# A change to a kernel

A Trainium2 kernel in raw Bass. Each change is traced through the code before it is run; then its result is given, and at the end why.

## The inputs

From the reference program:

~~~python
D_MODEL = 1024
BATCH = 1
SEQ = 512
DEPTH = 2
N_MIXERS = 2
N_POOL_LAYERS = (DEPTH + 1) // 2
N_MLA_LAYERS = DEPTH // 2
POOL_WINDOWS = (2, 4, 8, 16)
N_POOL_GROUPS = len(POOL_WINDOWS)
POOL_GROUP = D_MODEL // N_POOL_GROUPS
N_HEADS = D_MODEL // 128
QK_NOPE_DIM = 128
QK_ROPE_DIM = 64
V_HEAD_DIM = 128
Q_LORA_RANK = 3 * D_MODEL // 8
KV_LORA_RANK = D_MODEL // 8
QK_HEAD_DIM = QK_NOPE_DIM + QK_ROPE_DIM
ROPE_THETA = 10000.0
Q_BLOCK = 128
D_FF = ((8 * D_MODEL // 3 + 255) // 256) * 256
RMS_EPS = 1e-6
DEPTH_2 = 1
N_MIXERS_2 = 4
QBLOCK = 128
NORM_EPS = 1e-6
NEG_BIG = -1e30
F32 = jnp.float32
DA_HEADS = 8
DA_HEAD_DIM = 64
DA_IN_WIDTH = 3 * DA_HEADS * 2 * DA_HEAD_DIM
NSA_HEADS = 16
NSA_KV_GROUPS = 2
NSA_HEAD_DIM = 64
NSA_QBLOCK = 64
CMP_BLOCK = 32
CMP_STRIDE = 16
CMP_HIDDEN = 256
SEL_BLOCK = 64
N_SELECT = 8
WINDOW = 512
NSA_IN_WIDTH = NSA_HEADS * NSA_HEAD_DIM + 6 * NSA_KV_GROUPS * NSA_HEAD_DIM + 3 * NSA_HEADS
GDN_HEADS = 8
GDN_HEAD_DIM = 128
def setup_inputs(seed=0):
    out = dict(first_inputs(seed))
    for name, value in second_inputs(seed + 1).items():
        if name != "x":
            out[name + "_2"] = value
    return out
def setup_inputs(seed=0):
    import zlib
    import numpy as np
    out = dict(_drawn_inputs(seed))
    spreads = {}
    factors = {'mla_q_norm': 8.0,
     'mla_kv_norm': 6.359,
     'norm_ffn_2': 3.616,
     'da_q_norm_2': 3.797,
     'da_k_norm_2': 3.41,
     'da_subln_2': 3.66,
     'moe_b_group_2': 4.746,
     'moe_b_router_2': 7.007}
    for name, (base, spread) in spreads.items():
        noise = np.random.default_rng([zlib.crc32(name.encode()), seed]).standard_normal(out[name].shape)
        drawn = base * np.exp(spread * noise) if base else spread * noise
        out[name] = jnp.asarray(drawn.astype(out[name].dtype))
    for name, factor in factors.items():
        out[name] = (out[name] * factor).astype(out[name].dtype)
    return out
~~~

## The kernel

This version passes the check below. Parts that the changes do not touch are left out, as marked.

~~~python
from contextlib import ExitStack
from dataclasses import dataclass
import numpy as np
import concourse.bass as bass
from concourse import mybir
F32 = mybir.dt.float32
F32R = mybir.dt.float32r
I32 = mybir.dt.int32
U32 = mybir.dt.uint32
ALU = mybir.AluOpType
ACT = mybir.ActivationFunctionType
AX_X = mybir.AxisListType.X
P = 128
S = 512
T = S // P
D = 1024
C = D // P
# ... lines 18 to 20 left out
UNIT = 2048
SLOTS = 2
POOL_WINDOWS = (2, 4, 8, 16)
H = 8
# ... lines 25 to 27 left out
MLA_SCALE = 192.0 ** -0.5
ROPE_THETA = 10000.0
NEG = -1e30
# ... lines 31 to 38 left out
ROUNDS = S // P
U_POOL = 0
U_FFN0 = 1
FFN_UNITS = 3 * FC // 2
U_MLA = U_FFN0 + FFN_UNITS
U_MLA_OUT = U_MLA + 7
U_FFN1 = U_MLA + 11
U_DA = U_FFN1 + FFN_UNITS
U_DA_OUT = U_DA + 12
# ... lines 48 to 54 stand in the diff
    _at += _width
CONST_WIDTH = _at
BAND_WIDTH = 4 * (P + P + 16)
GAIN_COLS = {}
_at = 0
for _name, _width in (("mix0", C), ("ffn0", C), ("mix1", C), ("ffn1", C), ("mix2", C), ("moe", C),
                      ("q_lora", 3), ("kv_lora", 1), ("da_q", 1), ("da_k", 1), ("da_sub", 1)):
    GAIN_COLS[_name] = (_at, _width)
    _at += _width
GAIN_WIDTH = _at
@dataclass
class NormSems:
# ... lines 67 to 72 left out
    turned: object
# ... lines 74 to 79 left out
def down_unit(n):
    return 6 * n + 6 if n < E - 1 else 6 * n + 4
def constants():
    p = np.arange(P)
    out = np.zeros((P, CONST_WIDTH), np.float32)
    def put(name, value):
# ... lines 86 to 93 stand in the diff
    put("iota", np.broadcast_to(p[None, :], (P, P)))
    inv = np.float32(1.0) / np.float32(ROPE_THETA) ** (np.arange(0, ROPE, 2, dtype=np.float32) / np.float32(ROPE))
    put("inv_freq", inv[None, :])
    put("token1", p[:, None] + P * (np.arange(2 * T)[None, :] % T) + 1)
    put("priority", (G - np.arange(G))[None, :])
    put("turns", P * np.arange(ROUNDS + 1)[None, :])
    put("nobody", S + 1 + p[:, None])
    band = np.zeros((P, BAND_WIDTH), np.float32)
    for g, win in enumerate(POOL_WINDOWS):
        t, s = p[:, None], p[None, :]
        inside = (s - win < t) & (t <= s)
        first = np.where(inside, 1.0 / np.minimum(s + 1, win), 0.0) - (s == t)
        rest = np.where(inside, 1.0 / win, 0.0) - (s == t)
        s = np.arange(16)[None, :]
# ... lines 108 to 112 left out
def build_program(nc, stream, experts, x, positions, gains, rows, lams, router, consts, band, out, moe_rows):
    ctx = ExitStack()
    with ctx:
        def sb(name, shape, dt=F32, where=None):
            return (where or ctx).enter_context(nc.sbuf_tensor(name, shape, dt))
# ... lines 118 to 120 left out
        def sem(name):
            stage_sems.append(nc.alloc_semaphore(name))
            return stage_sems[-1]
        def recycle():
            nc.clear_and_free_semaphores(list(stage_sems))
            stage_sems.clear()
            nc.all_engine_barrier()
        PS = ctx.enter_context(nc.psum_tensor("PS", [P, 8, 512], F32))
# ... lines 129 to 136 stand in the diff
        AH = sb("AH", [P, C, S], F32R)
        AL = sb("AL", [P, C, S], F32R)
        wctx = ctx.enter_context(ExitStack())
        raw = sb("raw", [P, SLOTS, UNIT], where=wctx)
        WH = sb("WH", [P, SLOTS, UNIT], F32R, where=wctx)
        WL = sb("WL", [P, SLOTS, UNIT], F32R, where=wctx)
        def const(name):
            a, w = CONST_COLS[name]
            return cst[:, a:a + w]
# ... lines 146 to 148 left out
        ident = const("ident")
# ... lines 150 to 155 left out
        def load_unit(sp, u, turn=0):
# ... lines 157 to 159 left out
            src = stream[u, :, :] if isinstance(turn, int) else stream[bass.ds(v, 1), :, :].rearrange("a p n -> p (a n)")
            sp.dma_start(raw[:, u % SLOTS, :], src).then_inc(unit_landed[u % SLOTS], 16)
        def split_hi(act, u, turn=0):
            act.wait_ge(unit_landed[u % SLOTS], 16 * (u // SLOTS + 1) + 16 * turn)
            if u >= SLOTS:
                act.wait_ge(unit_used, u - SLOTS + 1 + SLOTS * turn)
            act.activation(WH[:, u % SLOTS, :], raw[:, u % SLOTS, :], ACT.Copy).then_inc(unit_hi, 1)
        def split_lo(dve, u, turn=0):
            dve.wait_ge(unit_hi, u + 1 + SLOTS * turn)
            dve.tensor_tensor(WL[:, u % SLOTS, :], raw[:, u % SLOTS, :], WH[:, u % SLOTS, :].bitcast(F32),
                              ALU.subtract).then_inc(unit_lo, 1)
# ... lines 171 to 174 left out
        def invert_root(block, tag, before_act, before_dve):
            meaned = sem(tag + "meaned")
            rooted = sem(tag + "rooted")
            inverted = sem(tag + "inverted")
            @block.scalar
            def _(act):
                before_act(act)
                act.wait_ge(meaned, 1)
                act.activation(rstd[:, 4:8], rstd[:, 0:4], ACT.Sqrt).then_inc(rooted, 1)
            @block.vector
            def _(dve):
                before_dve(dve)
                dve.tensor_scalar(rstd[:, 0:4], rstd[:, 0:4], 1.0 / D, EPS, ALU.mult, ALU.add).then_inc(meaned, 1)
                dve.wait_ge(rooted, 1)
                dve.reciprocal(rstd[:, 0:4], rstd[:, 4:8]).then_inc(inverted, 1)
                dve.wait_ge(inverted, 1)
        def normalize(block, tag, xs, gain_name=None, split=(), junk=None, tile_here=None,
# ... lines 192 to 197 left out
            turned = sem(tag + "turned")
            hi = sem(tag + "hi")
            lo = sem(tag + "lo")
            def squares_act(act):
                if junk is not None:
                    for n, t in enumerate(act_tiles):
# ... lines 204 to 206 left out
                        act.activation(junk[:, n % 2, :], X[:, t, :], ACT.Square,
                                       accum_out=rstd[:, t:t + 1]).then_inc(squared_a, 1)
# ... lines 209 to 219 left out
            def _(act):
                if meanwhile:
                    meanwhile[0](act)
                for u in split:
                    split_hi(act, u)
                if gain_name:
                    for c in range(C):
                        act.wait_ge(turned, c + 1)
                        act.activation(out_hi[:, c, :], PS[:, c, :], ACT.Copy,
                                       scale=gain_col(gain_name, c)).then_inc(hi, 1)
# ... lines 230 to 243 left out
            def _(pe):
                if gain_name:
                    for t in range(T):
                        pe.wait_ge(scaled, t + 1)
                        for c in range(C):
                            mm = pe.transpose(PS[:, c, t * P:(t + 1) * P], xs[:, t, c * P:(c + 1) * P], ident)
                            if t == T - 1:
                                mm.then_inc(turned, 1)
            return scaled, turned, lo
        def square_tile(act, b, n, t, junk=None):
            act.wait_ge(b.added, n + 1)
            if junk is None:
                junk = PS[:, 2 * t:2 * t + 2, :].rearrange("p a n -> p (a n)")
# ... lines 257 to 291 left out
        def pool_and_first_swiglu():
# ... lines 293 to 298 left out
            copied = sem("constants_copied")
# ... lines 300 to 306 left out
            mixed = sem("pool_mixed")
            b = norm_sems("n0")
            f = norm_sems("n1")
            with ExitStack() as tmp, nc.Block() as block:
# ... lines 311 to 321 left out
                def _(sp):
                    for t in range(T):
                        sp.dma_start(X[:, t, :], x[t * P:(t + 1) * P, :]).then_inc(tile_here[t], 16)
                    sp.dma_start(bands[:, :], band[:, :]).then_inc(tables_here, 16)
                    load_unit(sp, 0)
                    sp.dma_start(scale_row[:, :], rows[0:1, :].broadcast_to([P, D])).then_inc(row_here, 16)
                    load_unit(sp, 1)
                    sp.dma_start(cst[:, :], consts[:, :]).then_inc(consts_here, 16)
                    sp.dma_start(ffn_row[:, :], rows[3:4, :].broadcast_to([P, D])).then_inc(ffn_row_here, 16)
                    load_unit(sp, 2)
                    sp.dma_start(final_row[:, :], rows[1:2, :].broadcast_to([P, D])).then_inc(final_row_here, 16)
                @block.scalar
                def _(act):
                    act.dma_start(gain[:, :], gains[:, :]).then_inc(gains_here, 16)
                    act.wait_ge(gains_here, 16)
                    act.activation(spare[:, 0:1], gain[:, 0:1], ACT.Square).then_inc(copied, 1)
                    act.wait_ge(copied, 1)
                    act.activation(spare[:, 1:2], spare[:, 0:1], ACT.Sqrt).then_inc(copied, 1)
# ... lines 340 to 344 left out
                    def pooled_hi(t):
                        act.wait_ge(pooled, t + 1)
                        act.activation(AH[:, :, t * P:(t + 1) * P], tile_banks(t), ACT.Copy).then_inc(p_hi, 1)
                    pooled_hi(0)
                    act.wait_ge(w_scaled, 1)
                    for c in range(C):
                        w = slice(c * 256, (c + 1) * 256)
                        act.activation(WH[:, 0, w], raw[:, 0, w], ACT.Copy,
                                       scale=gain_col("mix0", c)).then_inc(unit_hi if c == C - 1 else w_hi, 1)
# ... lines 354 to 370 left out
                def _(dve):
# ... lines 372 to 383 left out
                    dve.tensor_tensor(w4, w4, scale_row[:, :].rearrange("p (g d) -> p g d", g=4).unsqueeze(2)
                                      .broadcast_to([P, 4, 2, 256]), ALU.mult).then_inc(w_scaled, 1)
# ... lines 386 to 398 left out
                    def add(t):
                        if t < T - 1:
                            dve.wait_ge(mixed, t + 1)
# ... lines 402 to 416 left out
                    tile_lo(dve, f, 1, 1)
                    add(3)
                    mean_tile(dve, f, 3, 3)
                    gain_tile(dve, f, 3, 3, rows_g, ffn_row)
                    split_lo(dve, 2)
# ... lines 422 to 429 stand in the diff
                    dve.tensor_scalar(gain[:, a:a + 1], gain[:, a:a + 1], 1.0 - LAMBDA_INIT, None,
                                      ALU.mult).then_inc(copied, 1)
                @block.tensor
                def _(pe):
                    pe.wait_ge(warmed, 1)
# ... lines 435 to 437 left out
                    for t in range(T):
                        pe.wait_ge(scaled, t + 1)
                        for c in range(C):
                            g = c // 2
                            acc = PS[:, 2 * t + c // 4, (c % 4) * P:(c % 4 + 1) * P]
# ... lines 443 to 450 left out
                    for t in range(T):
# ... lines 452 to 459 left out
                        mm.then_inc(mixed if t < T - 1 else unit_used, 1)
# ... lines 461 to 465 left out
        def square_sums(act, added, summed, junk, tiles):
            for n, t in enumerate(tiles):
# ... lines 468 to 470 left out
                act.activation(junk[:, n % 2, :], X[:, t, :], ACT.Square,
                               accum_out=rstd[:, t:t + 1]).then_inc(summed, 1)
# ... lines 473 to 499 left out
        def swiglu(block, tag, u0, silu, FH, FL, entered, meanwhile):
# ... lines 501 to 511 left out
            def _(act):
                act.sem_inc(gate_free, 2)
            @block.vector
            def _(dve):
                dve.sem_inc(up_free, 2)
                dve.sem_inc(h_lo, 1)
            @block.sync
            def _(sp):
                with nc.sync.Fori(0, n) as i:
                    for k in range(2):
                        load_unit(sp, u0 + 2 + k, i)
                for u in range(u0 + 2 * n + 2, u0 + FFN_UNITS + 2):
                    load_unit(sp, u)
            @block.tensor
            def _(pe):
                def pair(part, k, tokens):
# ... lines 528 to 533 left out
                for half in range(2):
                    tokens = slice(half * 256, half * 256 + 256)
                    pe.wait_ge(entered.lo, 2 * half + 2)
# ... lines 537 to 601 left out
        def mla_down(CTH, CTL, KR, rot, xs):
# ... lines 603 to 624 left out
            with ExitStack() as tmp, nc.Block() as block:
# ... lines 626 to 637 left out
                def _(sp):
                    sp.dma_start(pos[:, :], positions[:, :]).then_inc(rope_in, 16)
                    for u in range(U_MLA + 2, U_MLA + 5):
                        load_unit(sp, u)
                @block.tensor
                def _(pe):
# ... lines 644 to 674 left out
                    for t in range(T):
                        pe.wait_ge(scaled, 2 * (t + 1))
                        for c in range(4):
                            mm = pe.transpose(PS[:, 4 + c, t * P:(t + 1) * P], dn[:, t, c * P:(c + 1) * P], ident)
                            if t == T - 1:
                                mm.then_inc(turned, 1)
# ... lines 681 to 684 left out
                    mm.then_inc(turned, 1)
                @block.scalar
                def _(act):
# ... lines 688 to 690 left out
                    for t in range(T):
                        act.wait_ge(main_made, t + 1)
                        act.activation(dn[:, t, 0:Q_LORA], PS[:, t, 0:Q_LORA], ACT.Square,
                                       accum_out=sc[:, t:t + 1]).then_inc(squared, 1)
                        act.activation(dn[:, t, Q_LORA:512], PS[:, t, Q_LORA:512], ACT.Square,
                                       accum_out=sc[:, 4 + t:5 + t]).then_inc(squared, 1)
                    act.wait_ge(meaned, 2)
                    act.activation(sc[:, 8:16], sc[:, 0:8], ACT.Sqrt).then_inc(rooted, 1)
                    act.wait_ge(unit_used, U_MLA + 3)
                    act.activation(krt[0:ROPE, :], PS[0:ROPE, 4, :], ACT.Copy).then_inc(rope_made, 1)
                    act.wait_ge(rope_made, 2)
                    act.activation(kr[:, :, :, :].rearrange("p t a n -> p (t a n)"), PS[:, 5, 0:T * ROPE],
                                   ACT.Copy).then_inc(kr_copied, 1)
                    split_hi(act, U_MLA + 3)
                    for c in range(4):
                        act.wait_ge(turned, c + 1)
                        act.activation(CTH[:, c, :], PS[:, 4 + c, :], ACT.Copy,
                                       scale=gain_col("q_lora", c)).then_inc(hi, 1)
                    act.wait_ge(turned, 5)
                    act.activation(KR[:, :], PS[:, 0, :], ACT.Copy).then_inc(kr_out, 1)
                @block.vector
                def _(dve):
# ... lines 713 to 735 left out
                    dve.tensor_scalar(ang[:, 1, :, :], ang[:, 1, :, :], 0.5 * np.pi, None, ALU.add).then_inc(angle, 1)
# ... lines 737 to 740 left out
                    dve.wait_ge(squared, 2 * T)
# ... lines 742 to 744 left out
                    dve.reciprocal(sc[:, 0:8], sc[:, 8:16]).then_inc(inverted, 1)
                    dve.wait_ge(inverted, 1)
# ... lines 747 to 767 left out
        def mla_up(CTH, CTL, rot, QN, QR, KN, V):
            made = sem("mla_up_made")
            emptied = [sem("mla_up_emptied_act"), sem("mla_up_emptied_dve")]
            rotated = sem("mla_q_rotated")
            n_plain = 4 + 8 + 8 + 8
            with ExitStack() as tmp, nc.Block() as block:
                qr = sb("mla_qr", [P, T, 512], where=tmp)
                qrot = sb("mla_qrot", [P, T, H, 2, 32], where=tmp)
                qrm = sb("mla_qrm", [P, 2, 2, 512], where=tmp)
                def home(n):
# ... lines 778 to 789 stand in the diff
                        load_unit(sp, u)
                @block.tensor
                def _(pe):
                    for n in range(n_plain + 4):
                        if n >= 8:
                            pe.wait_ge(emptied[n % 2], (n - 8) // 2 + 1)
                        acc = PS[:, n % 8, :]
                        u = U_MLA + (3 if n < 4 else 4 if n < 8 else 5 if n < 12 else 6)
# ... lines 798 to 800 left out
                        if n < 4:
                            for c in range(3):
                                w = slice(c * 512, (c + 1) * 512)
# ... lines 804 to 817 left out
                        else:
                            for t in range(T):
                                pe.wait_ge(rotated, 4 * (t + 1))
                                src = qrot[:, t, 2 * (n - 28):2 * (n - 28) + 2, :, :]
# ... lines 822 to 828 left out
                def _(act):
                    split_hi(act, U_MLA + 4)
                    for n in range(0, n_plain + 4, 2):
                        act.wait_ge(made, n + 1)
                        dst, scale = home(n)
                        act.activation(dst, PS[:, n % 8, :], ACT.Copy, scale=scale).then_inc(emptied[0], 1)
                        if n in (4, 8, 12):
                            split_hi(act, U_MLA + 5 + (n - 4) // 4)
                @block.vector
                def _(dve):
                    split_lo(dve, U_MLA + 4)
                    for n in range(1, n_plain + 4, 2):
                        dve.wait_ge(made, n + 1)
                        dst, scale = home(n)
                        dve.tensor_scalar(dst, PS[:, n % 8, :], scale, None, ALU.mult).then_inc(emptied[1], 1)
                        if n in (5, 9, 13):
                            split_lo(dve, U_MLA + 5 + (n - 5) // 4)
                        if n in (5, 7, 9, 11):
                            t = (n - 5) // 2
                            dve.wait_ge(emptied[0], t // 2 + 1)
                            dve.wait_ge(emptied[1], t // 2 + 1)
                            if t >= 2:
                                dve.wait_ge(rotated, 4 * (t - 1))
                            for w in range(2):
                                dve.tensor_tensor(qrm[:, t % 2, w, :].rearrange("p (a n) -> p a n", n=32),
                                                  qr[:, t, :].rearrange("p (a n) -> p a n", n=32),
                                                  rot[:, w, t:t + 1, :].broadcast_to([P, 2 * H, 32]),
                                                  ALU.mult).then_inc(rotated, 1)
                            dve.wait_ge(rotated, 4 * t + 2)
                            by_sin, by_cos = (qrm[:, t % 2, w, :].rearrange("p (h a n) -> p h a n", a=2, n=32)
                                              for w in range(2))
                            dve.tensor_tensor(qrot[:, t, :, 0, :], by_cos[:, :, 0, :], by_sin[:, :, 1, :],
# ... lines 861 to 990 stand in the diff
            o_hi = sem("mo_hi")
            o_lo = sem("mo_lo")
            made = sem("mo_made")
            row_here = sem("ffn1_row_here")
            root_loaded = sem("mo_root_loaded")
            f = norm_sems("n3")
            with nc.Block() as block:
                def unit_into(pe, d, t):
                    u = u0 + d
                    for j in (2 * d, 2 * d + 1):
                        for half in range(2):
                            w = slice((j % 2) * D + half * 512, (j % 2) * D + half * 512 + 512)
                            mm = product(pe, PS[:, 2 * t + half, :], AH[:, j, t * P:(t + 1) * P],
# ... lines 1004 to 1007 left out
                def _(pe):
                    for t in range(T):
                        for c in range(C):
                            mm = pe.transpose(PS[:, c, t * P:(t + 1) * P], O[:, t, c * P:(c + 1) * P], ident)
                            if t == T - 1:
                                mm.then_inc(turned, 1)
# ... lines 1014 to 1022 left out
                def _(act):
                    for c in range(C):
                        act.wait_ge(turned, c + 1)
                        act.activation(AH[:, c, :], PS[:, c, :], ACT.Copy).then_inc(o_hi, 1)
                    for d in range(2, 4):
                        split_hi(act, u0 + d)
                @block.vector
                def _(dve):
                    for c in range(C):
                        dve.wait_ge(o_hi, c + 1)
                        dve.tensor_tensor(AL[:, c, :], PS[:, c, :], AH[:, c, :].bitcast(F32), ALU.subtract).then_inc(o_lo, 1)
                    for d in range(2, 4):
                        split_lo(dve, u0 + d)
                held.close()
                with ExitStack() as tmp:
# ... lines 1038 to 1044 left out
                    def _(sp):
                        sp.dma_start(ffn_row[:, :], rows[4:5, :].broadcast_to([P, D])).then_inc(row_here, 16)
                        for u in range(u0 + 2, U_FFN1 + 2):
                            load_unit(sp, u)
                    @block.tensor
                    def _(pe):
                        pe.wait_ge(unit_lo, u0 + 4)
                        for t in range(T):
                            mm = unit_into(pe, 2, t)
                            if t == T - 1:
                                mm.then_inc(unit_used, 1)
                            mm = unit_into(pe, 3, t)
                            mm.then_inc(made if t < T - 1 else unit_used, 1)
                            if t in (1, 2):
                                turn_tile(pe, f, t - 1, t - 1, rows_g)
                    @block.scalar
                    def _(act):
                        act.activation(spare[:, 3:4], ident[:, 0:1], ACT.Sqrt).then_inc(root_loaded, 1)
# ... lines 1063 to 1112 left out
            def _(dve):
                dve.wait_ge(final_row_here, 16)
                for t in range(T):
                    dve.scalar_tensor_tensor(X[:, t, :], X[:, t, :], rstd[:, t:t + 1], final_row[:, :], ALU.mult,
                                             ALU.mult).then_inc(gained, 1)
# ... lines 1118 to 1170 left out
            def _(sp):
                sp.dma_start(lam[:, :, :].rearrange("p a n -> p (a n)"),
                             lams.broadcast_to([P, 256])).then_inc(lam_here, 16)
                for u in range(U_DA + 2, U_DA + 6):
                    load_unit(sp, u)
                sp.wait_ge(gained, T)
                sp.dma_start(final_row[:, :], rows[2:3, :].broadcast_to([P, D])).then_inc(moe_gain_here, 16)
                for u in range(U_DA + 6, U_END):
                    load_unit(sp, u)
# ... lines 1180 to 1283 left out
                dve.tensor_scalar(unsloped[:, :], const("unslope"), gain_col("da_q"), None,
                                  ALU.mult).then_inc(lam_ready, 1)
# ... lines 1286 to 1325 left out
                def turn(j):
                    q = j % T
                    if j == 0:
                        pe.wait_ge(qk_here[0], 8)
                        pe.wait_ge(qk_here[1], 8)
                    pe.wait_ge(combined, j + 1)
                    if j >= 2:
                        pe.wait_ge(copied, j - 1)
                    for k in range(q + 1):
                        mm = pe.transpose(PS[:, 4 + j % 2, k * P:(k + 1) * P], buffer(j, 0)[:, k * P:(k + 1) * P], ident)
                    mm.then_inc(turned, 1)
                def weigh(j):
                    h, q = divmod(j, T)
                    pe.wait_ge(copied, j + 1)
                    if q == 0 and h >= 2:
                        pe.wait_ge(heads_out, h - 1)
                    for k in range(q + 1):
                        mm = pe.matmul(PS[:, 6 + h % 2, q * P:(q + 1) * P], turned_probs[:, j % 2, k * P:(k + 1) * P],
                                       V[:, k, h * P:(h + 1) * P], start=(k == 0), stop=(k == q))
                    mm.then_inc(weighed, 1)
# ... lines 1346 to 1468 left out
            def _(act):
                act.activation(spare[:, 3:4], ident[:, 0:1], ACT.Sqrt).then_inc(rooted, 1)
                act.wait_ge(step, 5)
                act.activation(stat[:, 1, :, :], stat[:, 0, :, :], ACT.Sqrt).then_inc(rooted, 1)
                for t in range(T):
                    act.wait_ge(b.turned, t + 1)
                    act.activation(AH[:, :, t * P:(t + 1) * P], tile_banks(t), ACT.Copy,
                                   scale=gain_col("da_sub")).then_inc(b.hi, 1)
                for d in range(2, 4):
                    split_hi(act, u0 + d)
                square_sums(act, added, sem("do_next_summed"), O, range(T))
# ... lines 1480 to 1571 left out
            def _(sp):
                sp.dma_start(wr[:, :, :].rearrange("p c n -> p (c n)"), router[0:P, :]).then_inc(here, 16)
                sp.dma_start(bias[:, :], router[P:P + 1, 0:20].broadcast_to([P, 20])).then_inc(here, 16)
                prefetch(sp, 0, 4)
                for t in range(T):
                    sp.wait_ge(gained, t + 1)
                    sp.dma_start(moe_rows[t * P:(t + 1) * P, :], rows_g[:, t, :]).then_inc(rows_stored, 16)
                sp.dma_start(moe_rows[S:S + P, :], rows_g[:, 0, :]).then_inc(rows_stored, 16)
                sp.dma_start(out[0:S, :].rearrange("(t p) d -> p t d", p=P), X[:, :, :]).then_inc(x_stored, 16)
                sp.dma_start(out[S:S + P, :], X[:, 0, :]).then_inc(x_stored, 16)
                prefetch(sp, 4, ERAW)
# ... lines 1583 to 1656 left out
                dve.tensor_scalar(both_r[:, T, :], const("iota")[:, 0:E], 0.0, None, ALU.mult).then_inc(selected, 1)
# ... lines 1658 to 1716 left out
                    ins = dve.tensor_scalar(onehot[:, k, :], const("iota"), slot[:, k:k + 1], None, ALU.is_equal)
# ... lines 1718 to 1731 left out
        def run_experts():
# ... lines 1733 to 1753 left out
            with ExitStack() as tmp, nc.Block() as block:
# ... lines 1755 to 1776 left out
                def _(sp):
                    sp.wait_ge(counted, 1)
                    final = sp.value_load(counts[0:1, 1:2], min_val=EUNITS // ERAW - 1,
                                          max_val=ROUNDS * EUNITS // ERAW - 1)
                    with nc.sync.Fori(0, final) as i:
                        following = (i + 1) % (EUNITS // ERAW)
                        for j in range(ERAW):
                            sp.wait_ge(unit_lo, ERAW * i + j + 1)
                            sp.dma_start(eraw[:, j, :],
                                         experts[bass.ds(following, 1), j, :, :].rearrange("a p n -> p (a n)")
                                         ).then_inc(landed[j], 16)
# ... lines 1788 to 1847 left out
                def _(act):
# ... lines 1849 to 1851 left out
                    with nc.scalar.Fori(0, rounds) as r:
# ... lines 1853 to 1868 left out
                        def y_out(n):
                            act.wait_ge(unit_used, EUNITS * r + down_unit(n) + 2 + ESLOTS)
                            act.wait_ge(y_free, E * r + n + 1)
                            act.activation(y[:, n % 2, :], PS[:, 5:7, :].rearrange("p a n -> p (a n)"), ACT.Copy,
                                           scale=share[:, n:n + 1]).then_inc(y_made, 1)
# ... lines 1874 to 1994 left out
        with ExitStack() as held:
            QN = sb("QN", [P, H, S], where=held)
            KN = sb("KN", [P, H, S], where=held)
            QR = sb("QR", [P, H // 2, S], where=held)
            KR = sb("KR", [P, S], where=held)
            V = sb("V", [P, T, D], where=held)
            with ExitStack() as tmp:
                CTH = sb("CTH", [P, 4, S], F32R, tmp)
                CTL = sb("CTL", [P, 4, S], F32R, tmp)
                rot = sb("rot", [P, 2, T, 32], where=tmp)
# ... lines 2005 to 2018 stand in the diff
        recycle()
        wctx.close()
        run_experts()
def lay_out(a):
    units = np.zeros((U_END, P, UNIT), np.float32)
    def chunks(w):
        return w.reshape(w.shape[0] // P, P, w.shape[1]).transpose(1, 0, 2)
    units[U_POOL] = a["pool_w"][0].reshape(4, 2, P, 256).transpose(2, 0, 1, 3).reshape(P, UNIT)
    for layer, u0 in ((0, U_FFN0), (1, U_FFN1)):
        for part, w in ((0, a["ffn_w_gate"][layer]), (1, a["ffn_w_up"][layer])):
            v = chunks(w).reshape(P, C, FC // 2, 256)
            units[u0 + part:u0 + FC:2] = v.transpose(2, 0, 1, 3).reshape(FC // 2, P, UNIT)
# ... lines 2031 to 2033 left out
    units[U_MLA] = w[:, 0:4, 0:512].reshape(P, UNIT)
# ... lines 2035 to 2086 left out
~~~

## The check

Each version is built for the chip and then run in the instruction-level simulator with its race detector on. The run must end, and the outputs must be finite and agree with the reference within bounds. A version can fail by a data race, a semaphore race, a deadlock, NaN or inf, wrong values, a read of memory that it has not written, or a refusal by the build. The simulator fills memory that was never written with NaN and refuses most reads of bytes that still belong to an earlier tile.

## Change 1, to the kernel above

~~~diff
--- before.py
+++ after.py
@@ -48,7 +48,7 @@
 U_END = U_DA + 16
 CONST_COLS = {}
 _at = 0
-for _name, _width in (("ident", P), ("causal", P), ("alibi", S), ("before", P), ("iota", P), ("unslope", H),
+for _name, _width in (("ident", P), ("causal", S), ("alibi", S), ("before", P), ("iota", P), ("unslope", H),
                       ("inv_freq", ROPE // 2), ("token1", 2 * T), ("priority", G), ("turns", ROUNDS + 1),
                        ("nobody", 1)):
     CONST_COLS[_name] = (_at, _width)
@@ -86,8 +86,8 @@
         a, w = CONST_COLS[name]
         out[:, a:a + w] = value
     put("ident", np.eye(P))
-    put("causal", np.where(p[None, :] <= p[:, None], 0.0, NEG))
     dist = p[:, None] + (S - P) - np.arange(S)[None, :]
+    put("causal", np.where(dist >= 0, 0.0, -NEG))
     put("alibi", np.where(dist >= 0, dist, -NEG))
     put("unslope", -(2.0 ** (8.0 * np.arange(1, H + 1) / H))[None, :])
     put("before", p[:, None] < p[None, :])
@@ -129,8 +129,6 @@
         X = sb("X", [P, T, D])
         cst = sb("cst", [P, CONST_WIDTH])
         gain = sb("gain", [P, GAIN_WIDTH])
-        identr = sb("identr", [P, P], F32R)
-        causalr = sb("causalr", [P, P], F32R)
         rstd = sb("rstd", [P, 8])
         spare = sb("spare", [P, 8])
         final_row = sb("final_row", [P, D])
@@ -422,8 +420,6 @@
                     tile_lo(dve, f, 2, 2)
                     tile_lo(dve, f, 3, 3)
                     dve.wait_ge(consts_here, 16)
-                    dve.tensor_copy(identr[:, :], ident).then_inc(copied, 1)
-                    dve.tensor_copy(causalr[:, :], const("causal")).then_inc(copied, 1)
                     a = GAIN_COLS["da_q"][0]
                     dve.tensor_scalar(gain[:, a:a + 1], gain[:, a:a + 1], 0.125, None, ALU.mult).then_inc(copied, 1)
                     a = GAIN_COLS["da_sub"][0]
@@ -778,12 +774,12 @@
                     if n < 4:
                         return qr[:, n, :], 1.0
                     if n < 12:
-                        return QN[:, n - 4, :], MLA_SCALE
+                        return QN[:, n - 4, :], -MLA_SCALE
                     if n < 20:
                         return KN[:, n - 12, :], 1.0
                     if n < 28:
                         return V[:, (n - 20) // 2, (n % 2) * 512:(n % 2 + 1) * 512], 1.0
-                    return QR[:, n - 28, :], MLA_SCALE
+                    return QR[:, n - 28, :], -MLA_SCALE
                 @block.sync
                 def _(sp):
                     for u in range(U_MLA + 5, U_MLA + 9):
@@ -861,130 +857,118 @@
                                               ALU.subtract).then_inc(rotated, 1)
                             dve.tensor_tensor(qrot[:, t, :, 1, :], by_cos[:, :, 1, :], by_sin[:, :, 0, :],
                                               ALU.add).then_inc(rotated, 1)
-        def attend(tag, maps, scores, V, O, units, prepare=None, head_squares=None):
-            scored = sem(tag + "scored")
-            maxed = sem(tag + "maxed")
-            exped = sem(tag + "exped")
-            factored = sem(tag + "factored")
-            combined = sem(tag + "combined")
-            turned = sem(tag + "turned")
-            copied = sem(tag + "copied")
-            weighed = sem(tag + "weighed")
-            emptied = sem(tag + "emptied")
-            ready = sem(tag + "ready")
-            squared = sem(tag + "squared")
-            N = H * T
-            ahead = 4 // maps
+        def mla_attend(QN, KN, QR, KR, V, O):
+            scored = sem("m_scored")
+            maxed = sem("m_maxed")
+            exped = sem("m_exped")
+            exp_loaded = sem("m_exp_loaded")
+            inverted = sem("m_inverted")
+            turned = sem("m_turned")
+            copied = sem("m_copied")
+            weighed = sem("m_weighed")
+            emptied = sem("m_emptied")
+            N = H // 2 * T
+            RING = 3
             with ExitStack() as tmp, nc.Block() as block:
-                probs = sb(tag + "probs", [P, 2, maps, S], where=tmp)
-                mixed = sb(tag + "mixed", [P, 2, S], where=tmp) if maps == 2 else None
-                turned_probs = sb(tag + "turned_probs", [P, 2, S], where=tmp)
-                neg_max = sb(tag + "neg_max", [P, N * maps], where=tmp)
-                total = sb(tag + "total", [P, N * maps], where=tmp)
-                factor = sb(tag + "factor", [P, N * maps], where=tmp)
-                junk = sb(tag + "junk", [P, 4, P], where=tmp) if head_squares is not None else None
-                neg_lambda, extra = prepare(tmp, block, ready) if prepare else (None, 0)
+                probs = sb("m_probs", [P, RING, 2, S], where=tmp)
+                turned_probs = sb("m_turned_probs", [P, 2, 2, S], where=tmp)
+                least = sb("m_least", [P, N, 2], where=tmp)
+                total = sb("m_total", [P, N, 2], where=tmp)
+                factor = sb("m_factor", [P, N, 2], where=tmp)
                 @block.tensor
                 def _(pe):
+                    def scores(i):
+                        pair, q = divmod(i, T)
+                        mine = slice(q * P, (q + 1) * P)
+                        keys = slice(0, (q + 1) * P)
+                        if i >= 2:
+                            pe.wait_ge(maxed, 2 * (i - 1))
+                        for m in range(2):
+                            half = slice(64 * m, 64 * m + 64)
+                            pe.matmul(PS[:, 2 * (i % 2) + m, keys], QR[half, pair, mine], KR[half, keys], start=True,
+                                      stop=False)
+                        for m in range(2):
+                            h = 2 * pair + m
+                            pe.matmul(PS[:, 2 * (i % 2) + m, keys], QN[:, h, mine], KN[:, h, keys], start=False,
+                                      stop=True).then_inc(scored, 1)
+                    def turn(j):
+                        for m in range(2):
+                            pe.wait_ge(exped, 2 * j + m + 1)
+                            if j >= 1:
+                                pe.wait_ge(copied, 2 * (j - 1) + m + 1)
+                            for k in range(j % T + 1):
+                                mm = pe.transpose(PS[:, 4 + m, k * P:(k + 1) * P],
+                                                  probs[:, j % RING, m, k * P:(k + 1) * P], ident)
+                            mm.then_inc(turned, 1)
+                    def weigh(j):
+                        pair, q = divmod(j, T)
+                        if j >= 2:
+                            pe.wait_ge(emptied, j - 1)
+                        for m in range(2):
+                            h = 2 * pair + m
+                            pe.wait_ge(copied, 2 * j + m + 1)
+                            for k in range(q + 1):
+                                mm = pe.matmul(PS[:, 6 + j % 2, m * P:(m + 1) * P],
+                                               turned_probs[:, j % 2, m, k * P:(k + 1) * P],
+                                               V[:, k, h * P:(h + 1) * P], start=(k == 0), stop=(k == q))
+                        mm.then_inc(weighed, 1)
+                    scores(0)
                     for i in range(N + 3):
+                        if i + 1 < N:
+                            scores(i + 1)
+                        if 0 <= i - 2 < N:
+                            turn(i - 2)
+                        if 0 <= i - 3 < N:
+                            weigh(i - 3)
+                @block.scalar
+                def _(act):
+                    act.activation(spare[:, 4:5], ident[:, 0:1], ACT.Exp).then_inc(exp_loaded, 1)
+                    for i in range(N + 2):
                         if i < N:
-                            h, q = divmod(i, T)
-                            if i >= ahead:
-                                pe.wait_ge(exped, maps * (i - ahead + 1))
-                            if i == 0 and extra:
-                                pe.wait_ge(ready, extra)
-                            for m in range(maps):
-                                scores(pe, h, q, m, PS[:, maps * (i % ahead) + m, 0:(q + 1) * P]).then_inc(scored, 1)
+                            w = (i % T + 1) * P
+                            for m in range(2):
+                                act.wait_ge(maxed, 2 * i + m + 1)
+                                act.activation(probs[:, i % RING, m, 0:w], probs[:, i % RING, m, 0:w], ACT.Exp,
+                                               bias=least[:, i, m:m + 1], scale=-1.0,
+                                               accum_out=total[:, i, m:m + 1]).then_inc(exped, 1)
                         j = i - 2
                         if 0 <= j < N:
-                            q = j % T
-                            pe.wait_ge(combined if maps == 2 else exped, j + 1)
+                            w = (j % T + 1) * P
                             if j >= 2:
-                                pe.wait_ge(copied, j - 1)
-                            src = mixed[:, j % 2, :] if maps == 2 else probs[:, j % 2, 0, :]
-                            for k in range(q + 1):
-                                mm = pe.transpose(PS[:, 4 + j % 2, k * P:(k + 1) * P], src[:, k * P:(k + 1) * P], ident)
-                            mm.then_inc(turned, 1)
-                        j = i - 3
-                        if 0 <= j < N:
-                            h, q = divmod(j, T)
-                            pe.wait_ge(copied, j + 1)
-                            if j >= 2:
-                                pe.wait_ge(emptied, j - 1)
-                            for k in range(q + 1):
-                                mm = pe.matmul(PS[:, 6 + j % 2, 0:P], turned_probs[:, j % 2, k * P:(k + 1) * P],
-                                               V[:, k, h * P:(h + 1) * P], start=(k == 0), stop=(k == q))
-                            mm.then_inc(weighed, 1)
-                @block.scalar
-                def _(act):
+                                act.wait_ge(weighed, j - 1)
+                            for m in range(2):
+                                act.wait_ge(turned, 2 * j + m + 1)
+                                act.activation(turned_probs[:, j % 2, m, 0:w], PS[:, 4 + m, 0:w],
+                                               ACT.Copy).then_inc(copied, 1)
+                        if i == 5:
+                            split_hi(act, U_MLA + 8)
+                @block.vector
+                def _(dve):
                     for i in range(N + 4):
                         if i < N:
                             w = (i % T + 1) * P
-                            for m in range(maps):
-                                n = maps * i + m
-                                act.wait_ge(maxed, n + 1)
-                                if i >= 2:
-                                    act.wait_ge(combined if maps == 2 else turned, i - 1)
-                                act.activation(probs[:, i % 2, m, 0:w], PS[:, maps * (i % ahead) + m, 0:w], ACT.Exp,
-                                               bias=neg_max[:, n:n + 1],
-                                               accum_out=total[:, n:n + 1]).then_inc(exped, 1)
-                        j = i - 2
-                        if 0 <= j < N:
-                            w = (j % T + 1) * P
-                            act.wait_ge(turned, j + 1)
-                            if j >= 2:
-                                act.wait_ge(weighed, j - 1)
-                            act.activation(turned_probs[:, j % 2, 0:w], PS[:, 4 + j % 2, 0:w],
-                                           ACT.Copy).then_inc(copied, 1)
-                        j = i - 4
-                        if 0 <= j < N and head_squares is not None:
-                            h, q = divmod(j, T)
-                            act.wait_ge(emptied, j + 1)
-                            if j >= 4:
-                                act.wait_ge(squared, j - 3)
-                            act.activation(junk[:, j % 4, :], O[:, q, h * P:(h + 1) * P], ACT.Square,
-                                           accum_out=head_squares[:, q, h:h + 1]).then_inc(squared, 1)
-                        if i == 1:
-                            for u in units:
-                                split_hi(act, u)
-                @block.vector
-                def _(dve):
-                    for i in range(N + 3):
-                        if i < N:
-                            w = (i % T + 1) * P
-                            for m in range(maps):
-                                n = maps * i + m
-                                dve.wait_ge(scored, n + 1)
-                                dve.tensor_reduce(neg_max[:, n:n + 1], PS[:, maps * (i % ahead) + m, 0:w], AX_X,
-                                                  ALU.max, negate=True).then_inc(maxed, 1)
+                            if i >= RING:
+                                dve.wait_ge(turned, 2 * (i - RING) + 2)
+                            for m in range(2):
+                                dve.wait_ge(scored, 2 * i + m + 1)
+                                dve.tensor_tensor_reduce(probs[:, i % RING, m, 0:w], PS[:, 2 * (i % 2) + m, 0:w],
+                                                         const("causal")[:, S - w:S], 1.0, -NEG * 1e8, ALU.add, ALU.min,
+                                                         least[:, i, m:m + 1]).then_inc(maxed, 1)
                         j = i - 1
                         if 0 <= j < N:
-                            n = maps * j
-                            w = (j % T + 1) * P
-                            dve.wait_ge(exped, maps * (j + 1))
-                            dve.reciprocal(factor[:, n:n + maps], total[:, n:n + maps]).then_inc(factored, 1)
-                            if maps == 2:
-                                dve.wait_ge(factored, 2 * j + 1)
-                                dve.scalar_tensor_tensor(factor[:, n + 1:n + 2], total[:, n:n + 1], neg_lambda,
-                                                         factor[:, n + 1:n + 2], ALU.mult,
-                                                         ALU.mult).then_inc(factored, 1)
-                                dve.wait_ge(factored, 2 * j + 2)
-                                if j >= 2:
-                                    dve.wait_ge(turned, j - 1)
-                                dve.scalar_tensor_tensor(mixed[:, j % 2, 0:w], probs[:, j % 2, 1, 0:w],
-                                                         factor[:, n + 1:n + 2], probs[:, j % 2, 0, 0:w], ALU.mult,
-                                                         ALU.add).then_inc(combined, 1)
-                        j = i - 3
+                            dve.wait_ge(exped, 2 * j + 2)
+                            dve.reciprocal(factor[:, j, :], total[:, j, :]).then_inc(inverted, 1)
+                        j = i - 4
                         if 0 <= j < N:
-                            h, q = divmod(j, T)
-                            n = maps * j
+                            pair, q = divmod(j, T)
                             dve.wait_ge(weighed, j + 1)
-                            dve.wait_ge(factored, maps * (j + 1))
-                            dve.tensor_scalar(O[:, q, h * P:(h + 1) * P], PS[:, 6 + j % 2, 0:P], factor[:, n:n + 1],
-                                              None, ALU.mult).then_inc(emptied, 1)
-                        if i == 1:
-                            for u in units:
-                                split_lo(dve, u)
+                            dve.wait_ge(inverted, j + 1)
+                            dve.tensor_tensor(O[:, q, 2 * pair * P:2 * (pair + 1) * P].rearrange("p (m d) -> p m d", m=2),
+                                              PS[:, 6 + j % 2, 0:2 * P].rearrange("p (m d) -> p m d", m=2),
+                                              factor[:, j, :].unsqueeze(2).broadcast_to([P, 2, P]),
+                                              ALU.mult).then_inc(emptied, 1)
+                        if i == 7:
+                            split_lo(dve, U_MLA + 8)
         def mla_out_and_second_swiglu(O, held):
             u0 = U_MLA_OUT
             turned = sem("mo_turned")
@@ -2005,14 +1989,7 @@
                 mla_down(CTH, CTL, KR, rot, QN[:, :, :].rearrange("p (t a) s -> p t (a s)", t=T))
                 mla_up(CTH, CTL, rot, QN, QR, KN, V)
             O = sb("mla_O", [P, T, D], where=held)
-            def mla_scores(pe, h, q, m, acc):
-                keys = slice(0, (q + 1) * P)
-                mine = slice(q * P, (q + 1) * P)
-                half = slice((h % 2) * 64, (h % 2) * 64 + 64)
-                pe.matmul(acc, QN[:, h, mine], KN[:, h, keys], start=True, stop=False)
-                pe.matmul(acc, QR[half, h // 2, mine], KR[half, keys], start=False, stop=False)
-                return pe.matmul(acc[:, q * P:(q + 1) * P], identr[:, :], causalr[:, :], start=False, stop=True)
-            attend("m", 1, mla_scores, V, O, (U_MLA + 8,))
+            mla_attend(QN, KN, QR, KR, V, O)
             recycle()
             mla_out_and_second_swiglu(O, held)
         differential_attention()
~~~

### Trace

1. Hunks in order.
- `CONST_COLS`: "causal" widens from P to S, so `cst` grows by 384 fp32 (1536 B) and later columns shift.
- `constants()`: "causal" becomes 0 where `dist >= 0`, else +1e30.
- `identr`, `causalr` removed (1024 B), with their two copies and two `copied` increments.
- `home`: QN and QR scaled by `-MLA_SCALE`.
- `attend` replaced by `mla_attend`: N = 16 trips of head pairs, RING = 3; banks 0-3 scores, 4-5 transposes, 6-7 outputs; new `probs`, `turned_probs`, `least`, `total`, `factor`; nine semaphores; unit `U_MLA + 8` split at trips 5 and 7.
- Call site: `mla_scores` dropped.

2. Mask and sign. With `dist = p + 384 - j` and the slice `[:, S - w:S]`, key k has j = 512 - w + k. For q = 0, w = 128, dist = p - k. For q = 3, dist = p + 384 - k. Both are causal. The banks hold -s, `probs` = -s + mask, and `least` = min = -max s. `Exp` with `scale=-1.0, bias=least` gives exp(s - max s), and masked keys give exp(-1e30) = 0. The seed `-NEG * 1e8` = 1e38 is below the fp32 maximum of 3.4e38. The Trainium skill does not say how `tensor_tensor_reduce` orders its arguments; scale 1.0, seed, add, min is the reading under which the line is consistent. It has one PSUM tensor input, within the limit of one.

3. Removed copies. `copied` loses two increments. The printed waits on it in that function are `act.wait_ge(copied, 1)`, met by the engine's own activation. Further waits or uses of `identr` could stand only in lines left out.

4. Space. Old `probs` 4096 B plus `turned_probs` 4096 B. New `probs` 3×2×512×4 = 12288 B, `turned_probs` 8192 B, three statistics of 128 B. Growth is about 12.8 KiB with `cst`. At this stage X 16, AH and AL 32, weight slots 48, QN 16, KN 16, QR 8, KR 2, V 16, O 16, `final_row` 4, `cst` about 6 and temporaries 20.4 KiB give about 200 KiB. `mla_up` holds CTH, CTL, `qr`, `qrot` and `qrm` (40 KiB) where this stage holds O and temporaries (36.4 KiB), so this stage is not the peak. Other allocations are left out, so no exact total can be formed.

5. Score banks, TensorE against VectorE. `scores(i)` writes bank `2*(i%2)+m` after `maxed >= 2*(i-1)`. For i = 2 that is 2, both reductions of trip 0, which read banks 0 and 1. For i = 15 it is 28, trips 0 to 13, and 13 last used banks 2 and 3. VectorE waits `scored >= 2*i+m+1`, raised by the closing matmul of that bank. Both directions are ordered.

6. Row tiles. Do two row tiles write one bank unordered? The rope matmul for m = 0 reads partitions 0-63 into bank a, the one for m = 1 reads 64-127 into bank a+1, so the two 64-row tiles use separate banks. The 128-row matmul then accumulates on each. The Trainium skill, "TensorE: Matmul & The Clock Gate", states that matmuls start and end in program order, which puts the `start=True` write before the accumulation. Each bank has one group, and both matmuls cover the same columns `keys`. The width is at most 512.

7. `probs` ring. VectorE writes slot `i % 3` after `turned >= 2*(i-3)+2`: 2 at i = 3, both transposes of trip 0; 26 at i = 15, trip 12. Those transposes waited `exped`, so the earlier in-place `Exp` is finished as well. ScalarE waits `maxed >= 2*i+m+1` before reading `probs` and `least`. `turn(j)` waits `exped >= 2*j+m+1`. Each read covers `0:w`, written in the same trip.

8. Banks 4-5 and `turned_probs`. `turn(j)` overwrites bank 4+m after `copied >= 2*(j-1)+m+1`: for j = 1, values 1 and 2, exactly the copies of trip 0. ScalarE copies after `turned >= 2*j+m+1` and `weighed >= j-1`; at j = 2 that is `weigh(0)`, last reader of slot 0. `weighed` rides on the last matmul of m = 1, and program-order completion of matmuls covers m = 0.

9. Banks 6-7. `weigh(j)` runs two groups in one bank, columns 0:128 then 128:256. Does the second `start=True` spoil the first? The Trainium skill, "PSUM — Partial Sum Buffer", states that such a matmul clears the bits of the bank and leaves the data. Group m = 0 ends at `stop=(k == q)` before group m = 1 begins, so its sum stays readable. The overwrite waits `emptied >= j-1` (trip j-2), and VectorE reads after `weighed >= j+1`. `factor[:, j, :]` is read after `inverted >= j+1`, `total` after `exped >= 2*j+2`. Four pairs by four tiles fill all of O.

10. Cycles. TensorE trip i: `scores(i+1)` needs reduction i-1, `turn(i-2)` needs exp i-2 and copy i-3, `weigh(i-3)` needs copy i-3 and empty i-5. VectorE trip i needs `turn(i-3)` and `scores(i)` (TensorE trip i-1), exp i-1, and `weigh(i-4)` (TensorE trip i-1). ScalarE trip i needs reduction i, `weigh(i-4)` (TensorE trip i-1), and `turn(i-2)` (TensorE trip i). TensorE trip i needs VectorE trip i-1 (reduction i-1, empty i-5) and ScalarE trip i-1 (copy i-3). The order TensorE i, ScalarE copy i, VectorE i+1, ScalarE exp i+1 therefore holds no cycle. Tails: TensorE trip 18 weighs 15, ScalarE trip 17 copies 15, VectorE trip 19 empties 15. Final counts: `scored`, `maxed`, `exped`, `turned`, `copied` 32; `weighed`, `inverted`, `emptied` 16. Each semaphore has a single incrementing engine.

11. Split of unit `U_MLA + 8`. `split_hi` at ScalarE trip 5 waits on `unit_landed` and `unit_used >= U_MLA + 7`, neither raised inside this block. `mla_up` loads through `U_MLA + 8` and uses units through `U_MLA + 6`. `split_lo` at VectorE trip 7 waits `unit_hi`, which ScalarE reaches after its trip 5, dependent only on VectorE trips up to 5.

12. Added warm-up. `act.activation(spare[:, 4:5], ident[:, 0:1], ACT.Exp)` reads `cst`, loaded in the first stage, and writes a column that no printed line touches. `exp_loaded` has no wait and at value 1 blocks nothing. The clearing happens in `recycle()` after the block closes.

13. Weighing. No printed line yields a race, a cycle, an unwritten read or a wrong value. What remains open is the total space and the argument reading of `tensor_tensor_reduce`. The riskiest new access is the VectorE overwrite of `probs[:, i % RING, m, 0:w]`, closed by `dve.wait_ge(turned, 2 * (i - RING) + 2)`. The version is expected to pass.

Verdict before the run: it passes the check (chance of passing: 77 in 100).

### Result

The version passed the check. It also gave the right result on a Trainium2 chip.

## Why change 1 passed

A near version failed with a data race:

~~~text
PsumBankConflict: PSUM bank conflict (core 0): PE WRITE(PS) and the earlier DVE READ(PS) both use PSUM bank 6, partitions 0-31, and nothing orders them: the earlier instruction is DVE instruction #250 and engine PE is only synchronized with DVE instructions through #243.
Prior Instruction I-2901 : DVE TensorTensor wait:S[m_inverted]>=1 out=[dt.float32@mla_O_set:[[4096, 128], [1, 256]]] in=[dt.float32@PS_set+3072:[[4096, 128], [512, 2], [1, 128]], dt.float32@m_factor_set:[[32, 128], [1, 2], [0, 128]]] op=AluOpType.mult  update:S[m_emptied]++1
[cut]
~~~

From that version to this one:

~~~diff
--- before.py
+++ after.py
@@ -903,13 +903,11 @@
                     def weigh(j):
                         pair, q = divmod(j, T)
-                        if q == 0 and pair:
-                            pe.wait_ge(emptied, T * (pair - 1) + 1)
+                        if j >= 2:
+                            pe.wait_ge(emptied, j - 1)
                         for m in range(2):
                             h = 2 * pair + m
                             pe.wait_ge(copied, 2 * j + m + 1)
-                            if j >= T:
-                                pe.wait_ge(emptied, j - T + 1)
                             for k in range(q + 1):
-                                mm = pe.matmul(PS[:, 6 + m, q * P:(q + 1) * P],
+                                mm = pe.matmul(PS[:, 6 + j % 2, m * P:(m + 1) * P],
                                                turned_probs[:, j % 2, m, k * P:(k + 1) * P],
                                                V[:, k, h * P:(h + 1) * P], start=(k == 0), stop=(k == q))
@@ -967,5 +965,5 @@
                             dve.wait_ge(inverted, j + 1)
                             dve.tensor_tensor(O[:, q, 2 * pair * P:2 * (pair + 1) * P].rearrange("p (m d) -> p m d", m=2),
-                                              PS[:, 6:8, q * P:(q + 1) * P],
+                                              PS[:, 6 + j % 2, 0:2 * P].rearrange("p (m d) -> p m d", m=2),
                                               factor[:, j, :].unsqueeze(2).broadcast_to([P, 2, P]),
                                               ALU.mult).then_inc(emptied, 1)
~~~

The fragile place is PSUM banks 6 and 7, where `weigh(j)` writes while VectorE empties earlier trips into `O`.

The rule comes from the message and from the Trainium skill, "PSUM — Partial Sum Buffer": two engines must be kept apart by bank × quadrant, even on disjoint columns.

This version gives each trip one whole bank, `PS[:, 6 + j % 2, m * P:(m + 1) * P]`. Trip j+1 writes the other bank while trip j is read. Trip j+2 returns only after `pe.wait_ge(emptied, j - 1)`: `weigh(2)` waits for 1, the read of trip 0.

The near version wrote `PS[:, 6 + m, q * P:(q + 1) * P]`, so every trip used both banks, and VectorE read `PS[:, 6:8, q * P:(q + 1) * P]`. I-2901 waits `m_inverted>=1`, so it is the read of trip 0: offset 3072 is 6 × 512, and `[512, 2]` spans both banks. The TensorE write is not printed. It is likely `weigh(1)`, which writes columns 128:256 of bank 6 with no `emptied` wait, since neither `q == 0 and pair` nor `j >= T` holds at j = 1. Those waits guarded reuse of columns, not of the bank.

By that page such an overlap raises `PSUM_COLLISION` on trn2; no chip run of the near version is shown.

The trace in hindsight. One figure is off: step 4 gave the growth as about 12.8 KiB, but it is 12288 B for `probs` and `turned_probs` plus 1536 B for `cst` less 1024 B for `identr` and `causalr`, which is 12800 B or 12.5 KiB. Step 9 decided it: the write to bank `6 + j % 2` waits `emptied >= j-1`, the read of trip j-2. It left unsaid that the alternation by `j % 2` is what keeps trip j+1 off the bank being read. Step 13 named the `probs` ring as riskiest, while the near version failed on banks 6 and 7.

Step 2 guessed the argument order of `tensor_tensor_reduce`; the correct values bear that reading out. Steps 3, 4 and 11 rested on left-out lines: further waits on `copied` or uses of `identr`, other allocations, and the `unit_used` increments. The pass settles these: the build found space and no wait hung.

To carry over. When a change repacks matmul outputs in PSUM while another engine empties them, list for each trip the banks written and the banks still being read, and check that a wait orders every shared bank. A wait that covers only reuse of the same columns is not enough.
